# A change to a kernel

A Trainium2 kernel in raw Bass for eight cores. Each change is traced through the code before it is run; then its result is given, and at the end why.

## The inputs

From the reference program:

~~~python
D_MODEL = 2048
BATCH = 1
SEQ = 8192
DEPTH = 2
MEM_LEN = 256
HEAD_DIM = 128
N_MIX_HEADS = D_MODEL // HEAD_DIM
MEM_HEADS = 4
MEM_W = MEM_HEADS * HEAD_DIM
ATTN_GROUPS = ((128, 1), (512, 4), (2048, 16))
ATTN_HEADS = N_MIX_HEADS - MEM_HEADS
HEADS_PER_GROUP = ATTN_HEADS // len(ATTN_GROUPS)
ATTN_W = ATTN_HEADS * HEAD_DIM
ATTN_OUT_W = HEADS_PER_GROUP * HEAD_DIM
BLK = 128
SGU_GROUPS = ATTN_HEADS
SGU_GROUP_DIM = HEAD_DIM
SGU_W = SGU_GROUPS * SGU_GROUP_DIM
SGU_CHUNK = 128
ROT_DIM = HEAD_DIM // 4
ROPE_THETA = 500000.0
FFN_HIDDEN = ((8 * D_MODEL // 3 + 255) // 256) * 256
NORM_EPS = 1e-6
LN_EPS = 1e-5
NEG_INF = -1e30
kernel_name = 'hybrid_dilated_attn_gmlp_memory_trunk'
def setup_inputs(seed: int = 0) -> dict:
    key = jax.random.key(seed)
    ks = jax.random.split(key, 24)
    n_a = (DEPTH + 1) // 2
    n_b = DEPTH // 2
    def dense(k, shape, fan_in):
        return jax.random.normal(k, shape, jnp.float32) * (fan_in ** -0.5)
    def gain(k, shape):
        return 1.0 + 0.02 * jax.random.normal(k, shape, jnp.float32)
    def small(k, shape):
        return 0.02 * jax.random.normal(k, shape, jnp.float32)
    x = jax.random.normal(ks[0], (BATCH, SEQ, D_MODEL), jnp.float32)
    mem = jax.random.normal(ks[1], (BATCH, MEM_LEN, D_MODEL), jnp.float32)
    offset = jax.random.randint(ks[2], (BATCH, 1), 0, 4096, dtype=jnp.int32)
    positions = offset + jnp.arange(SEQ, dtype=jnp.int32)[None, :]
    return {
        'x': x,
        'mem': mem,
        'positions': positions,
        'mix_norm': gain(ks[3], (DEPTH, D_MODEL)),
        'mem_norm': gain(ks[4], (DEPTH, D_MODEL)),
        'w_mem_kv': dense(ks[5], (DEPTH, D_MODEL, 2 * MEM_W), D_MODEL),
        'ffn_norm': gain(ks[6], (DEPTH, D_MODEL)),
        'w_gate': dense(ks[7], (DEPTH, D_MODEL, FFN_HIDDEN), D_MODEL),
        'w_up': dense(ks[8], (DEPTH, D_MODEL, FFN_HIDDEN), D_MODEL),
        'w_down': dense(ks[9], (DEPTH, FFN_HIDDEN, D_MODEL), FFN_HIDDEN),
        'attn_w_in': dense(ks[10], (n_a, D_MODEL, 3 * ATTN_W + MEM_W), D_MODEL),
        'attn_w_out': dense(ks[11], (n_a, ATTN_OUT_W + MEM_W, D_MODEL), ATTN_OUT_W + MEM_W),
        'sgu_w_in': dense(ks[12], (n_b, D_MODEL, 2 * SGU_W + MEM_W), D_MODEL),
        'sgu_ln_g': gain(ks[13], (n_b, SGU_W)),
        'sgu_ln_b': small(ks[14], (n_b, SGU_W)),
        'sgu_w_spatial': dense(ks[15], (n_b, SGU_GROUPS, SGU_CHUNK, SGU_CHUNK), SGU_CHUNK),
        'sgu_b_spatial': gain(ks[16], (n_b, SGU_GROUPS, SGU_CHUNK)),
        'sgu_w_out': dense(ks[17], (n_b, SGU_W + MEM_W, D_MODEL), SGU_W + MEM_W),
        'final_norm': gain(ks[18], (D_MODEL,)),
    }
~~~

## The kernel

This version passes the check below. Parts that the changes do not touch are left out, as marked.

~~~python
import heapq
import numpy as np
import concourse.bass as bass
import concourse.mybir as mybir
from contextlib import ExitStack
from concourse.bass_utils import run_bass_kernel_spmd
F32 = mybir.dt.float32
BF16 = mybir.dt.bfloat16
F16 = mybir.dt.float16
I32 = mybir.dt.int32
AF = mybir.ActivationFunctionType
ALU = mybir.AluOpType
NCORES = 8
TOK = 1024
DM = 2048
# ... lines 16 to 19 left out
KB = 1024
# ... lines 21 to 23 left out
class Op:
    __slots__ = ("eng", "ins", "wr", "dur", "deps", "raw", "prio", "slot", "cnt", "pos", "start",
                 "end", "cons", "after", "follow", "nd", "lat", "tbl", "waits", "sig", "clk", "ready", "land")
class Prog:
# ... lines 28 to 80 left out
        o.after = list(after)
# ... lines 82 to 160 left out
    def sync(self):
        know = {e: {} for e in ENGS}
        for o in self.glob:
# ... lines 164 to 166 left out
            for d, raw in o.deps.items():
# ... lines 168 to 179 left out
            for key, (val, d) in need.items():
                implied = False
                for key2, (val2, d2) in need.items():
                    if key2 != key and d2.clk.get(key, 0) >= val:
# ... lines 184 to 239 left out
class Buf:
    def __init__(self, nc, name, off, nbytes, dt, parts=128, arena=None):
        self.off, self.nbytes = off, nbytes
        self.es = 2 if dt in (BF16, F16) else 4
# ... lines 244 to 253 left out
    def r(self, lo=0, hi=None):
        hi = self.n if hi is None else hi
        return ("S", self.off + lo * self.es, self.off + hi * self.es)
    def r3(self, nb, stride, lo, hi):
        return [("S", self.off + (b * stride + lo) * self.es, self.off + (b * stride + hi) * self.es) for b in range(nb)]
XB = [("g3", 0, 512), ("g3", 1, 512), ("g3", 2, 512), ("g3", 3, 512), ("g2", 0, 512), ("g1", 0, 128),
      ("own", 0, 512), ("own", 1, 512)]
XOFF = np.concatenate([[0], np.cumsum([16 * b[2] for b in XB])]).tolist()
W0_V = {2: (0, 1), 1: (4, 5), 0: (8, 9)}
W0_K = {2: (2, 3), 1: (6, 7), 0: (10, 11)}
W0_QM = (12, 13)
# ... lines 265 to 271 stand in the diff
BPLACE = [[(185, 7, 121, 0, 136, 17, 128), (114, 178, 185, 168, 121, 18, 136), (128, 10, 112, 0, 175, 18, 120),
           (144, 189, 128, 152, 112, 18, 175), (120, 0, 145, 11, 183, 129, 190), (113, 152, 122, 169, 129, 145, 183)],
          [(185, 9, 120, 0, 136, 17, 129), (178, 154, 185, 143, 17, 119, 136), (9, 0, 40, 126, 150, 184, 176),
           (134, 158, 10, 168, 40, 184, 150), (127, 3, 120, 176, 135, 10, 35), (154, 192, 127, 113, 120, 0, 10)]]
UPLACE = [[[(32, 39), (25, 199.46875), (161, 143), (192, 149)], [(40, 26), (32, 183), (136, 198.71875), (167, 160)],
           [(26, 18), (41, 33), (136, 199.46875), (176, 159)]],
# ... lines 278 to 280 left out
def build():
    nc = bass.Bass("TRN2", target_bir_lowering=False)
    P = Prog(nc)
    def din(name, shape, dt=F32):
        return nc.dram_tensor(name, list(shape), dt, kind="ExternalInput").ap()
    xo = din("xo", [TOK, DM])
# ... lines 287 to 293 left out
    gfin_d = din("gfin", [128, DM])
    w0 = din("w0", [26, 128, 4096])
    wo0 = din("wo0", [4, 128, 4096])
    wkv = din("wkv", [8, 128, 4096])
    w1 = din("w1", [14, 128, 4096])
    wo1 = din("wo1", [8, 128, 4096])
    wgu = din("wgu", [88, 128, 4096])
    wd = din("wd", [2, 128, NFF * DM])
    lngb_d = din("lngb", [128, 24])
    bsp_d = din("bsp", [128, 1536])
    wst_d = din("wst", [128, 1536])
# ... lines 305 to 311 stand in the diff
        return Buf(nc, name, off, nbytes, dt, arena=arena)
    arenas = [(nc.alloc_sbuf_tensor_at(f"units{i}", [128, n], F16, offset=BASE + lo), lo)
              for i, (lo, n) in enumerate(((0, 24 * KB), (112 * KB, 46 * KB + 384)))]
    def unit_arena(off):
        return arenas[off >= 112 * KB]
    xs = sb("xs", 48 * KB, 64 * KB, F32)
# ... lines 318 to 321 left out
    tabs = {b: sb(f"tab{b}", o_ * KB, 4 * KB, F32) for b, o_ in ((0, 136), (1, 140), (2, 144), (3, 148), (4, 192), (6, 54), (7, 58))}
# ... lines 323 to 333 left out
    hTq = sb("hTq", 0, 32 * KB, F16)
    Sq = [sb(f"Sq{i}", (128 + 8 * i) * KB, 8 * KB, F16) for i in range(3)]
    fring = [sb(f"fr{i}", o_ * KB, 8 * KB, F16) for i, o_ in enumerate((112, 184, 120, 192))]
    fT = [sb(f"ft{i}", o_ * KB, 8 * KB, F16) for i, o_ in enumerate((152, 160))]
    fst = [sb(f"fs{i}", 40 * KB + 4096 * i, 4096, F16) for i in range(2)]
    snap = [sb(f"snap{i}", 168 * KB + 2048 * i, 2048, F32) for i in range(6)]
    upb = [sb(f"upb{i}", 180 * KB + 1024 * i, 1024, F16) for i in range(4)]
    sgb = [sb(f"sgb{i}", 200 * KB + 1024 * i, 1024, F16) for i in range(3)]
    gfin = sb("gfin", 134 * KB, 8 * KB, F32)
    G1 = sb("G1", 152 * KB, 32 * KB, F16)
    memT1p = sb("memT1p", 160 * KB, 8 * KB, F16)
# ... lines 345 to 353 stand in the diff
    wsT = sb("wsT", 200 * KB, 3 * KB, F16)
    onesh = sb("onesh", 188 * KB, 256, F16)
    tV = [sb(f"tV{i}", o_ * KB, 4 * KB, F16) for i, o_ in enumerate((200, 184, 188))]
    tU = sb("tU", 40 * KB, 8 * KB, F16)
    snv = sb("snv", 152 * KB, 32 * KB, F32)
    snapU = [sb(f"snu{i}", (192 + 2 * i) * KB, 2 * KB, F32) for i in range(4)]
    ut = [sb(f"ut{i}", o_ * KB, KB, F16) for i, o_ in enumerate((203, 38, 39))]
    memKTs = [sb("memKT0", 180 * KB, 2048), sb("memKT1", 184 * KB, 2048, F16)]
    memVs = [sb("memV0", 182 * KB, 2048), sb("memV1", 186 * KB, 2048)]
    pts = [[sb(f"pt{l}_{i}", o_ * KB + 1024 * i, 1024) for i in range(3 - l)] for l, o_ in enumerate((192, 188))]
    rdm = sb("rdm", 190 * KB, 2048, F32)
    pm = [sb(f"pm{i}", 195 * KB + 1024 * i, 1024) for i in range(2)]
    xnA = [sb(f"xnA{i}", 192 * KB + 4096 * i, 4096, F16) for i in range(2)]
    xnB = [sb("xnB0", 44 * KB, 4096, F16), sb("xnB1", 40 * KB, 4096, F16)]
# ... lines 368 to 383 left out
    idh = sb("idh", o, 256, F16)
# ... lines 385 to 389 left out
    def bankb(b):
        return psall[:, b, :].bitcast(F16)
# ... lines 392 to 403 left out
    def kreg(k):
        return ("K", k)
# ... lines 406 to 415 left out
    def dve(f, rd, wr, n, acc=1, **kw):
        return P.op("dve", f, rd, wr, dvet(n, acc), **kw)
    def spdma(f, rd, wr, slot, mb, **kw):
        return P.op("sp", f, rd, wr, mb / 0.33, slot=slot, **kw)
    def pooldma(f, rd, wr, slot, mb, **kw):
        return P.op("pool", f, rd, wr, mb / 0.33, slot=slot, **kw)
    class Ring:
        order = (96, 104, 112, 120)
        n = 0
        bufs = {}
        gen = {}
        def load(self, src, half=False, at=None, parts=1):
# ... lines 428 to 430 left out
            key = (at, half)
            if key not in self.bufs:
                self.bufs[key] = sb(f"ring{at}_{int(half)}", at * KB, 8 * KB, F16 if half else BF16)
            self.gen[at] = self.gen.get(at, 0) + 1
            rb = self.bufs[key]
            if parts == 1:
                pooldma(lambda g: g.dma_start(out=rb.ap, in_=src), [], [rb.r()], f"w{at}", 2.1)
                return rb
            n = rb.n // parts
            return rb, [(lambda i=i: pooldma(lambda g: g.dma_start(out=rb[i * n:(i + 1) * n], in_=src[:, i * n:(i + 1) * n]), [],
# ... lines 441 to 451 left out
    def interleave(a, b):
        na, nb = len(a), len(b)
        j = 0
        for i, f in enumerate(a):
            f()
            while j < nb and (j + 1) * na <= (i + 1) * nb:
                b[j]()
                j += 1
        while j < nb:
            b[j]()
            j += 1
    dve(lambda v: v.memset(eps_ap, EPS), [], [kreg("eps")], 1)
    dve(lambda v: v.memset(ones, 1.0), [], [ON_R], 128)
    dve(lambda v: v.memset(wsrc.ap, 1.0), [], [wsrc.r()], 512)
    act(lambda a: a.activation(out=small[254:255], in_=eps_ap, func=AF.Sin), [kreg("eps")], [kreg("warm")], 1, tbl="sin")
    spdma(lambda q: q.dma_start(out=gT.ap, in_=gT_d), [], [gT.r()], "c1", 0.1)
    spdma(lambda q: q.dma_start(out=invf, in_=invf_d), [], [kreg("invf")], "c3", 0.1)
# ... lines 469 to 492 left out
        for lo, src, sc, rg in ((0, tcm, 1.0, []), (n, tang, invf[qs, 1:2], [kreg("invf")])):
# ... lines 494 to 555 left out
        def front(after=()):
# ... lines 557 to 570 left out
            def f():
                lo = k * step + base
                dst = sg[lo:lo + n]
                f_ = lambda v: v.scalar_tensor_tensor(out=dst, in0=dst, scalar=gT[g0 + k:g0 + k + 1], in1=rb[0:n], op0=ALU.mult, op1=ALU.mult)
                if own is None:
                    dve(f_, [sg.r(lo, lo + n), rb.r(0, n), gT.r()], [sg.r(lo, lo + n)], n)
                else:
                    dve(f_, [sg.r(lo, lo + n), rb.r(0, n), gT.r()], [sg.r(lo, lo + n)], n)
# ... lines 579 to 655 left out
            def f():
                b = nextbank(P0B)
                for k0 in range(0, 16, 2):
                    v_mm(b, tt, k0)
                v_out(b, tt)
# ... lines 661 to 671 left out
            def f():
                w = weights(("k", gi, u // 2), w0[W0_K[gi][u // 2]])
                b = nextbank(P0B)
                c0 = (u % 2) * 128
                for hf in range(2):
                    pe([(lambda t, k=k: t.matmul(bank(b)[:, 0:n], w[k * 256 + c0:k * 256 + c0 + 128], hb[k * n:(k + 1) * n],
                                                 start=(k == 0), stop=(k == 15))) for k in range(hf * 8, hf * 8 + 8)],
                       [w.r(), hb.r(hf * 8 * n, (hf + 1) * 8 * n)], [PB(b)], n)
                def tile(hd):
                    lo = hd * HALO + TILE0[bi] * 128
                    return KTh[lo:lo + n], [KTh.r(lo, lo + n)]
                if u == 0:
                    put.append(rotary(b, bi, 128))
                    return
                copy_rows(b, n, None, *tile(u - 1), 0, 1)
                copy_rows(b, n, 0, *tile(3), u, 1)
                put[0](u - 1, *tile(u - 1), 1)
                if u == 3:
                    put[0](3, *tile(3), 1)
# ... lines 691 to 701 left out
    def own_v(gi):
        units = []
        def unit(j):
            def f():
                ws = [weights(("v", gi, h), w0[W0_V[gi][h]]) for h in range(2)]
                b = nextbank(P0B)
                for hf in range(2):
                    pe([(lambda t, k=k, hf=hf: t.matmul(
                        bank(b), own_tile(hT[k * TOK:(k + 1) * TOK], gi, j), ws[hf][(k % 8) * 512:(k % 8 + 1) * 512],
                        start=(hf == 0 and k == 0), stop=(hf == 1 and k == 15))) for k in range(hf * 8, hf * 8 + 8)],
                       [ws[hf].r(), hT.r(hf * 8 * TOK, (hf + 1) * 8 * TOK)], [PB(b)], 512)
                lo = (gi * 8 + j) * 512
                act(lambda a: a.copy(out=Vo[lo:lo + 512], in_=bank(b)), [PB(b)], [Vo.r(lo, lo + 512)], 512)
            return f
        return [unit(j) for j in range(8)]
    def mem_units(layer, mT, KT, VT):
        units = []
        def kunit(m):
            def f():
                w = weights(("mk", layer, m // 2), wkv[layer * 4 + m // 2])
                b = nextbank(P0B)
                c0 = (m % 2) * 128
                pe([(lambda t, k=k: t.matmul(bank(b)[:, 0:256], w[k * 256 + c0:k * 256 + c0 + 128], mT[k * 256:(k + 1) * 256],
                                             start=(k == 0), stop=(k == 15))) for k in range(16)],
                   [w.r(), mT.r(0, 4096)], [PB(b)], 256)
                act(lambda a: a.copy(out=KT[m * 256:(m + 1) * 256], in_=bank(b)[:, 0:256]), [PB(b)],
                    [KT.r(m * 256, (m + 1) * 256)], 256)
            return f
        def vunit(mt):
            def f():
                ws = [weights(("mv", layer, h), wkv[layer * 4 + 2 + h]) for h in range(2)]
                b = nextbank(P0B)
                for hf in range(2):
                    pe([(lambda t, k=k, hf=hf: t.matmul(bank(b), mT[(hf * 8 + k) * 256 + mt * 128:(hf * 8 + k) * 256 + mt * 128 + 128],
                                                 ws[hf][k * 512:(k + 1) * 512], start=(hf == 0 and k == 0), stop=(hf == 1 and k == 7)))
                        for k in range(8)], [ws[hf].r(), mT.r(0, 4096)], [PB(b)], 512)
                act(lambda a: a.copy(out=VT[mt * 512:(mt + 1) * 512], in_=bank(b)), [PB(b)],
                    [VT.r(mt * 512, (mt + 1) * 512)], 512)
            return f
        return [kunit(m) for m in range(4)] + [vunit(mt) for mt in range(2)]
    def qk_units(s):
# ... lines 743 to 745 left out
        def unit(x, u, th):
            def f():
                pc, c = divmod(x * 3 + u, 2)
                w = weights(("qk", s, pc), w0[W0_S + s * 3 + pc])
                b = nextbank(OB)
                proj(b, 512, [(lambda t, k=k: t.matmul(
                    bank(b), w[k * 256 + c * 128:k * 256 + c * 128 + 128], hT[k * TOK + th * 512:k * TOK + th * 512 + 512],
                    start=(k == 0), stop=(k == 15))) for k in range(16)], [w.r()] + hT.r3(16, TOK, th * 512, th * 512 + 512))
                def tile(i):
                    row = x * 3 + i
                    lo = row * TOK
                    st = (1, 4, 8)[row // 2] if row % 2 else 16
                    m = 512 // st
                    dst = qk[lo:lo + TOK].rearrange("p (r m) -> p r m", r=st)[:, :, th * m:(th + 1) * m] if st > 1 else qk[lo + th * 512:lo + th * 512 + 512]
                    return dst, qk.r3(st, 2 * m, lo + th * m, lo + (th + 1) * m), st
                def copy(i, src, to):
                    dst, rg, st = tile(i)
                    copy_rows(b, 512, src, dst, rg, to, st)
                if u == 0:
                    put[x, th] = rotary(b, 6 + th, 96)
                    copy(2, 3, 1)
                    return
                copy(u - 1, None, 0)
                copy(2, 0, u + 1)
                put[x, th](u - 1, *tile(u - 1))
                if u == 2:
                    put[x, th](2, *tile(2))
# ... lines 773 to 780 left out
            def f():
                w = weights(("qm", m // 2), w0[W0_QM[m // 2]])
                c = m % 2
                b = nextbank(OB)
                proj(b, 512, [(lambda t, k=k: t.matmul(
                    bank(b), w[k * 256 + c * 128:k * 256 + c * 128 + 128], hT[k * TOK + th * 512:k * TOK + th * 512 + 512],
                    start=(k == 0), stop=(k == 15))) for k in range(16)], [w.r()] + hT.r3(16, TOK, th * 512, th * 512 + 512))
                lo = m * TOK + th * 512
                act(lambda a: a.copy(out=qmT[lo:lo + 512].rearrange("p (t r i) -> p t r i", t=4, i=8),
                                     in_=bank(b).rearrange("p (t i r) -> p t r i", i=8, r=16)), [PB(b)], [qmT.r(lo, lo + 512)], 512)
# ... lines 791 to 910 left out
    def attend(s):
# ... lines 912 to 923 left out
        def batch(gi, items, masks):
# ... lines 925 to 956 left out
            def pv():
                mm2 = []
                for (kv, q_ap, nq, pvs), off in zip(items, offs):
                    for (h, c0, ncl, acc_ap, den_ap) in pvs:
                        rhs = q[off + c0:off + c0 + ncl]
                        s1 = ("a", h) not in touched
# ... lines 963 to 1006 left out
    def x_load(t, after=()):
# ... lines 1008 to 1023 left out
    def add_x(b, t, j):
        xa = xs[t * DM + j * 512:t * DM + j * 512 + 512]
        xr = xs.r(t * DM + j * 512, t * DM + j * 512 + 512)
# ... lines 1027 to 1075 left out
    def quads(c):
        cs = slice(c * 128, (c + 1) * 128)
        a11, a12, a21, a22 = (quarter(th, hf)[:, :, cs] for th in range(2) for hf in range(2))
        s1, s2, s4 = (S3[i][:, :, cs] for i in range(3))
# ... lines 1080 to 1083 left out
        def tt(out, x, y_, op, rd, wr):
            dve(lambda v: v.tensor_tensor(out=out, in0=x, in1=y_, op=op), rd, wr, 1024, 2)
        tt(s1, a21, a22, ALU.add, hr(1, 0) + hr(1, 1), sr(0))
        tt(a21, a11, a21, ALU.subtract, hr(0, 0) + hr(1, 0), hr(1, 0))
        tt(s2, s1, a11, ALU.subtract, sr(0) + hr(0, 0), sr(1))
        tt(s4, a12, s2, ALU.subtract, hr(0, 1) + sr(1), sr(2))
    OUTB = (0, 1, 2, 3)
    def oproj0(t, j):
        b = nextbank(OUTB)
        mm = [(lambda t_, k=k, i=i: t_.matmul(bank(b), attnT[k * TOK + t * 128:k * TOK + t * 128 + 128],
                                              wso[j][k * 512:k * 512 + 512], start=(i == 0), stop=(i == 7)))
              for i, k in enumerate((4, 5, 6, 7, 0, 1, 2, 3))]
# ... lines 1096 to 1124 left out
    def ffn(layer, tiles_done, half_done):
        bufs = {}
# ... lines 1127 to 1129 left out
        done_ = set()
        def pump():
            prog = True
            while prog:
                prog = False
                held_ = []
                for e in list(todo_):
                    key, lo, hi, req, fn = e
                    if all(r in done_ for r in req) and not any(a < hi and lo < b for a, b in live.values()) \
# ... lines 1139 to 1141 left out
                        done_.add(key)
# ... lines 1143 to 1149 left out
        def retire(*keys):
            for k in keys:
                del live[k]
            pump()
        def rslot(p):
            return (((2, 1), (1, 2))[layer], ((3, 0), (0, 3))[layer])[p // 2 % 2][p % 2]
        def load_pair(i):
            for p in (2 * i, 2 * i + 1):
                rb = bufs[p] = fring[rslot(p)]
                pooldma(lambda g_, rb=rb, p=p: g_.dma_start(out=rb.ap, in_=wgu[layer * NFF + p]), [], [rb.r()], f"f{rslot(p)}", 2.1)
        def mem1_kv(x):
            w = memw
            def one(c):
                b = 6 + c
                so, sr = mst[x // 2][c * 256:(c + 1) * 256], mst[0].r(c * 256, (c + 1) * 256)
                if x < 2:
                    mm = [(lambda t, k=k: t.matmul(bank(b)[:, 0:256], w[k * 256 + c * 128:k * 256 + c * 128 + 128], memT1[k * 256:(k + 1) * 256],
                                                   start=(k == 0), stop=(k == 15))) for k in range(16)]
                    dst, key = mk1d[:, (2 * x + c) * 256:(2 * x + c + 1) * 256], f"mk1d{2 * x + c}"
                else:
                    mm = [(lambda t, k=k: t.matmul(bank(b)[:, 0:256], memT1[k * 256 + c * 128:k * 256 + c * 128 + 128], w[k * 256:(k + 1) * 256],
                                                   start=(k == 0), stop=(k == 15))) for k in range(16)]
                    lo = c * 512 + (x - 2) * 256
                    dst, key = mv1d[:, lo:lo + 256], f"mv1d{c}{x - 2}"
                pe(mm, [w.r(), memT1.r()], [PB(b)], 256)
                act(lambda a: a.copy(out=so, in_=bank(b)[:, 0:256]), [PB(b)], [sr], 256)
                spdma(lambda q: q.dma_start(out=dst, in_=so), [sr], [kreg(key)], f"mk{c}", 0.07)
            for c in range(2):
                one(c)
        def tsum(p):
            w, T = bufs[p], fT[p % 2]
            dve(lambda v: v.tensor_tensor(out=T[0:2048], in0=w[1024:3072], in1=w[0:2048], op=ALU.subtract),
                [w.r(0, 3072)], [T.r(0, 2048)], 2048, 2)
            dve(lambda v: v.tensor_tensor(out=T[2048:3072], in0=w[2048:3072], in1=T[0:1024], op=ALU.subtract),
                [w.r(2048, 3072), T.r(0, 1024)], [T.r(2048, 3072)], 1024, 2)
            return dve(lambda v: v.tensor_tensor(out=T[3072:4096], in0=w[3072:4096], in1=T[2048:3072], op=ALU.subtract),
                       [w.r(3072, 4096), T.r(2048, 3072)], [T.r(3072, 4096)], 1024, 2)
        def take(pool, ctr):
            ctr[0] += 1
            return pool[ctr[0] % len(pool)]
        up_i = [0]
        def groups(i):
            return ((0, 1, 2), (3, 1, 0))[i] if i < 2 else ((1, 2, 0), (2, 0, 1), (0, 1, 2))[(i - 2) % 3]
# ... lines 1193 to 1214 stand in the diff
            def S(i):
                return (lambda k: A2[i][k * 256:(k + 1) * 256], [A2[i].r()])
            def q(b, h, W, wr, mv, first=False):
                g_, rg = mv
                pe([(lambda t, k=k: t.matmul(bank(b)[:, h * 256:(h + 1) * 256], W[:, k * 128:(k + 1) * 128], g_(k), start=(first and k == 0), stop=False,
                                             skip_group_check=True)) for k in range(4)], [wr] + rg, [PB(b)], 256)
            def t_(i):
                return T[i * 512:(i + 1) * 512], T.r(i * 512, (i + 1) * 512)
            def a():
                q(Z, 0, half(pw, 0), rgs[0], raw(0, 0), True)
                q(Z, 1, *t_(0), S(0))
                act(lambda a: a.copy(out=bank(P_).rearrange("p (a c) -> p a c", c=256), in_=bank(Z)[:, 0:256].unsqueeze(1).to_broadcast([128, 2, 256])),
                    [PB(Z)], [PB(P_)], 512)
                act(lambda a: a.copy(out=s5.ap, in_=bank(Z)[:, 256:512]), [PB(Z)], [s5.r()], 256)
            def b():
                q(P_, 1, *t_(2), S(1))
                q(P_, 0, half(pw, 1), rgs[0], raw(1, 0))
                dve(lambda v: v.tensor_tensor(out=bank(Q_)[:, 0:256], in0=bank(P_)[:, 256:512], in1=s5.ap, op=ALU.add), [PB(P_), s5.r()], [PB(Q_)], 256)
            def c():
                q(P_, 1, *t_(1), S(3))
                q(Q_, 0, half(qw, 1), rgs[1], S(2))
# ... lines 1236 to 1242 stand in the diff
            A = {(kh, h): (q4[:, kh * 4:kh * 4 + 4, h * 256:(h + 1) * 256],
                           [hq_r(hf * 8 + kh * 4 + k, th * 512 + h * 256, 256) for k in range(4)]) for kh in range(2) for h in range(2)}
            S = [(b_.ap.rearrange("p (k t) -> p k t", t=256), [b_.r()]) for b_ in a2b[f]]
            for o_, x, y_, op in ((S[0], A[0, 1], A[1, 1], ALU.add), (S[1], S[0], A[0, 0], ALU.subtract), (S[2], A[1, 0], S[1], ALU.subtract),
                                  (S[3], A[0, 0], A[0, 1], ALU.subtract)):
                dve(lambda v, o_=o_, x=x, y_=y_, op=op: v.tensor_tensor(out=o_[0], in0=x[0], in1=y_[0], op=op), x[1] + y_[1], o_[1], 1024, 2, after=[anchor[0]])
        def steps(p):
            w, T = bufs[p], fT[p % 2]
            X, Y, V = (2 * g_ + p % 2 for g_ in groups(p // 2))
            sb_ = fst[p // 2 % 2]
            def prod(b, W, blk, mv, first, last):
                f, rg = mv
                pe([(lambda t, k=k: t.matmul(bank(b), W[blk * 1024 + k * 128:blk * 1024 + k * 128 + 128], f(k),
                                             start=(first and k == 0), stop=(last and k == 7), skip_group_check=True)) for k in range(8)],
                   [W.r(blk * 1024, blk * 1024 + 1024)] + rg, [PB(b)], 512)
            def snapshot(b):
                s_ = take(snap, sn_i)
                act(lambda a: a.copy(out=s_.ap, in_=bank(b)), [PB(b)], [s_.r()], 512)
                return s_
# ... lines 1262 to 1269 left out
            def f1():
                prod(X, w, 0, hq(0, 0), True, False)
                st["s1"] = snapshot(X)
            def f2():
                prod(Y, w, 3, hq(1, 0), True, True)
                u = st["u0"] = take(upb, up_i)
                s1 = st["s1"]
                dve(lambda v: v.tensor_tensor(out=u.ap, in0=bank(Y), in1=s1.ap, op=ALU.add), [PB(Y), s1.r()], [u.r()], 512)
            def f3():
                prod(X, T, 2, sq_(1), False, False)
                st["s2"] = snapshot(X)
            def f4():
                prod(V, T, 1, hq(0, 1), True, False)
                st["s7"] = snapshot(V)
            def f5():
                prod(X, T, 0, sq_(0), False, False)
                s7 = st["g1"] = st["s7"]
                dve(lambda v: v.tensor_tensor(out=s7.ap, in0=bank(X), in1=s7.ap, op=ALU.add), [PB(X), s7.r()], [s7.r()], 512)
            def f6():
                prod(V, T, 3, hq(1, 1), False, True)
                u = take(upb, up_i)
                s2, g1 = st["s2"], st["g1"]
                dve(lambda v: v.tensor_tensor(out=u.ap, in0=bank(V), in1=s2.ap, op=ALU.add), [PB(V), s2.r()], [u.r()], 512)
                hidden(1, g1.ap, g1.r(), u)
            def f7():
                prod(X, w, 2, sq_(2), False, True)
                hidden(0, bank(X), PB(X), st["u0"])
                if p % 2:
                    stored.append(spdma(lambda q: q.dma_start(out=hid[:, :, (p - 1) * 256:(p + 1) * 256].rearrange("t p c -> p t c"),
                                                              in_=sb_.ap.rearrange("p (t c) -> p t c", t=4)), [sb_.r()],
                                        [kreg(f"hid{p - 1}"), kreg(f"hid{p}")], f"h{p // 2 % 2}", 0.55, land=4.0 if p < NFF - 4 else 9.0))
            def snap1():
                st["s1"] = snapshot(X)
            def up0():
                u = st["u0"] = take(upb, up_i)
                s1 = st["s1"]
# ... lines 1306 to 1314 stand in the diff
            X, Y, V = ((2 * g_, 2 * g_ + 1) for g_ in groups(i))
# ... lines 1316 to 1328 stand in the diff
        BS = {(n, k): sb(f"b{layer}_{n}_{k}", o_ * KB, DGROUPS[steps_[n][0]][1] * 512, F16) for n in range(6) for k, o_ in zip(BKEYS, BPLACE[layer][n])}
        due = [0.0]
        def need(n, tp, late=False):
            due[0] += 0.01
            return down0[0] + 200.0 * (4 * n + tp) + (6.0 if late and n == 0 else -100.0) + due[0]
# ... lines 1334 to 1336 left out
        def unit_want(g, tp):
# ... lines 1338 to 1345 left out
            def load():
                spdma(lambda q: q.dma_start(out=u.ap, in_=hid[tp][:, f0 * 256:(f0 + G) * 256]),
                      [kreg(f"hid{f0 + k}") for k in range(G)], [u.r(), kreg(f"unit{g}_{tp}")], f"u{tp}", G * 0.066)
            def tt(out, x, y_, op, rd, wr):
                dve(lambda v: v.tensor_tensor(out=out, in0=x, in1=y_, op=op), rd, wr, n, 2, prio=need(2 * g, tp))
            def s1():
                tt(s_[0], a21, a22, ALU.add, r[0, 1] + r[1, 1], [sr[0]])
            def s23():
                tt(s_[1], s_[0], a11, ALU.subtract, [sr[0]] + r[0, 0], [sr[1]])
                tt(a21, a11, a21, ALU.subtract, r[0, 0] + r[0, 1], r[0, 1])
            def s4():
                tt(s_[2], a12, s_[1], ALU.subtract, r[1, 0] + [sr[1]], [sr[2]])
            want(("U", g, tp), u, 0, G * 256, [("hid", f0 + G - 1)], load)
            want(("U1", g, tp), v_, 0, n, [("U", g, tp)], s1)
            want(("U2", g, tp), v_, n, 2 * n, [("U1", g, tp)], s23)
            want(("U3", g, tp), v_, 2 * n, 3 * n, [("U2", g, tp)], s4)
        def step_want(n):
            G = DGROUPS[steps_[n][0]][1]
            w_ = G * 256
            base = DGROUPS[steps_[n][0]][0] * DM + steps_[n][1] * G * 1024
            def load(key):
                o_ = base + ("B11", "B21", "B12", "B22").index(key) * w_
                b_ = BS[n, key]
                want((n, key), b_, 0, w_, [], lambda: pooldma(lambda q: q.dma_start(out=b_.ap, in_=wd[layer][:, o_:o_ + w_]),
                                                              [kreg("unit0_3")] if n == 1 else [], [b_.r()],
                                                              f"b{key}", G * 0.131))
            def sum_(x, y_, o_):
                last = o_ == "T4"
                mark = [kreg("lastsum")] if n == 5 and last else []
                x, y_, o_ = (BS[n, k] for k in (x, y_, o_))
                c = G * 64
                for i in range(4):
                    sl = slice(i * c, (i + 1) * c)
                    dve(lambda v, sl=sl: v.tensor_tensor(out=o_[sl], in0=x[sl], in1=y_[sl], op=ALU.subtract),
                        [x.r(sl.start, sl.stop), y_.r(sl.start, sl.stop)], [o_.r(sl.start, sl.stop)] + mark, c, 2, prio=need(n, 0, last))
            def t2():
                sum_("B22", "T1", "T2")
                sum_("B22", "B12", "B12")
                done_.add((n, "T3"))
# ... lines 1385 to 1390 left out
        def dsets(n, tps):
# ... lines 1392 to 1398 left out
            def A(kh, h):
                return (lambda u, k: u[0][(kh * hG + k) * 256 + h * 128:(kh * hG + k) * 256 + h * 128 + 128], lambda u: uq(u[0], G, kh, h), "U")
            def S(i):
                o_ = i * hG * 128
                return (lambda u, k: u[1][o_ + k * 128:o_ + k * 128 + 128], lambda u: [u[1].r(o_, o_ + hG * 128)], f"U{i + 1}")
            def prod(b, a_, u, key, first, last):
                f, rg, _ = a_
                w = BS[n, key]
                pe([(lambda t, k=k: t.matmul(bank(b), f(u, k), w[k * 512:(k + 1) * 512], start=(first and k == 0), stop=(last and k == hG - 1),
                                             skip_group_check=True)) for k in range(hG)], [w.r()] + rg(u), [PB(b)], 512)
            j1, j2 = 2 * jp, 2 * jp + 1
            prods = ((0, A(0, 0), "B11", True, False, 0, j1), (1, A(1, 0), "B21", True, True, 0, j1),
                     (0, S(1), "T2", False, False, 1, j1), (2, A(0, 1), "B12", True, False, 1, j2),
                     (0, S(0), "T1", False, False, 1, j2), (2, A(1, 1), "T4", False, True, 1, j1),
                     (0, S(2), "B22", False, True, 0, j2))
            for i in (0, 3, 2, 4, 6, 1, 5) if n == 0 else range(7):
                b, a_, key, first, last, dt, j = prods[i]
                for tp in tps:
# ... lines 1417 to 1421 left out
                    if tp == 3:
                        retire((n, key))
                    if jp == 1 and i in (2, 4, 5, 6):
                        retire((("U2", "U1", "U", "U3")[(2, 4, 5, 6).index(i)], g, tp))
        def fits(*bufs_):
            for b in bufs_:
                r = b.r()
                assert not any(a < r[2] and r[1] < e for a, e in live.values())
        def hold(key, buf):
            live[key] = buf.r()[1:]
# ... lines 1432 to 1443 stand in the diff
                down0[0] = P.prio + 1000.0
                for th in range(2):
                    for hf in range(2):
                        live["q", th, hf] = hTq.r((th * 2 + hf) * 4096, (th * 2 + hf + 1) * 4096)[1:]
                for j in range(3):
                    hold(("S", j), Sq[j])
                for j in range(4):
                    hold(("fr", j), fring[j])
                for j in range(2):
                    hold(("ft", j), fT[j])
                    hold(("fs", j), fst[j])
                for k, bl in (("sn", snap), ("up", upb), ("sg", sgb)):
                    for j, b in enumerate(bl):
                        hold((k, j), b)
                done_.add(("hid", DGROUPS[0][1] - 1))
# ... lines 1459 to 1461 left out
            if i == NPAIR - 1:
                break
            if i == 0:
                a_, b_, c_, d_ = (steps(q) for q in range(4))
                todo = [a_[0], b_[0], a_[1], b_[1], c_[9], d_[9], c_[10], d_[10]] + [f[j] for j in range(2, 7) for f in (a_, b_)]
            elif i == 1:
                todo = [f[j] for j in (7, 8, 2, 3, 4, 5, 6) for f in (c_, d_)]
# ... lines 1469 to 1503 stand in the diff
            retire((("q", 0, 0), ("q", 0, 1), ("S", 1), ("q", 1, 0), ("S", 0), ("q", 1, 1), ("S", 2))[i])
            if i == 5:
                retire(("ft", 0), ("ft", 1))
        retire(("fr", rslot(NFF - 2)), ("fr", rslot(NFF - 1)), ("fs", (NPAIR - 1) % 2))
        retire(*[("sn", i) for i in range(6)], *[("up", i) for i in range(4)], *[("sg", i) for i in range(3)])
        for g in range(3):
            done_.add(("hid", sum(DGROUPS[g]) - 1))
        pump()
        for n, (g, jp) in enumerate(steps_):
# ... lines 1513 to 1535 left out
    def done0(tp, fits):
        if tp in (1, 2):
            at = (32, 192)[tp - 1]
            fits(sb("", at * KB, 8 * KB, F16, unit_arena(at * KB)))
# ... lines 1540 to 1544 left out
    def blocks_v(cb):
        w0_, w1_ = wv[cb]
        def raw(w, c):
            return (lambda k: w[k * 512 + c * 256:k * 512 + c * 256 + 256], w.ap.rearrange("p (k c) -> p k c", c=512)[:, :, c * 256:c * 256 + 256],
                    [w.r(k * 512 + c * 256, k * 512 + c * 256 + 256) for k in range(8)])
        def t_(i):
            return (lambda k: tV[i][k * 256:(k + 1) * 256], tV[i].ap.rearrange("p (k c) -> p k c", c=256), [tV[i].r()])
        return {"B11": raw(w0_, 0), "B12": raw(w0_, 1), "B21": raw(w1_, 0), "B22": raw(w1_, 1), "T1": t_(0), "T2": t_(1), "T4": t_(2)}
    def sums_v(B):
        for o_, x, y_ in (("T1", "B12", "B11"), ("T2", "B22", "T1"), ("B12", "B22", "B12"), ("T4", "B21", "T2")):
            dve(lambda v, o_=o_, x=x, y_=y_: v.tensor_tensor(out=B[o_][1], in0=B[x][1], in1=B[y_][1], op=ALU.subtract),
                B[x][2] + B[y_][2], B[o_][2], 2048, 2)
# ... lines 1557 to 1559 left out
        t0, st = ts[0], ts[1] - ts[0]
        ap = G1.ap.rearrange("p (t r) -> p t r", r=2048)[:, t0:t0 + st + 1:st, lo:lo + n]
        return ap, [G1.r(t * 2048 + lo, t * 2048 + lo + n) for t in ts]
    def v_unit(cb, B, pair):
        X, Y = vset[0] % 4, 4 + vset[0] % 2
        V = Y
        vset[0] += 1
        st = {}
        def A(hf, th):
# ... lines 1569 to 1572 left out
        def prod(b, a_, key, first, last):
            f, rg = a_
            w, _, wr = B[key]
            for i, t in enumerate(pair):
                pe([(lambda e, k=k, i=i, t=t: e.matmul(bank(b)[:, i * 256:(i + 1) * 256], f(k, t), w(k), start=(first and i == 0 and k == 0),
                                             stop=(last and i == 1 and k == 7), skip_group_check=True)) for k in range(8)],
                   wr + rg, [PB(b)], 256)
        def snapshot(b):
            i = sv_i[0] % 4
            sv_i[0] += 1
            ap = snv.ap.rearrange("p (t r) -> p t r", r=1024)[:, 2 * i:2 * i + 2, 768:1024]
            rg = [snv.r(t * 1024 + 768, (t + 1) * 1024) for t in (2 * i, 2 * i + 1)]
            act(lambda a: a.copy(out=ap, in_=two(bank(b))), [PB(b)], rg, 512)
            return ap, rg
# ... lines 1587 to 1597 left out
        def add(dst, a_, a_r, s_):
            dve(lambda v: v.tensor_tensor(out=dst[0], in0=a_, in1=s_[0], op=ALU.add), a_r + s_[1], dst[1], 512)
            gelu(dst, dst[0], dst[1])
        def f1():
            prod(X, A(0, 0), "B11", True, False)
            st["s1"] = snapshot(X)
        def f2():
            prod(Y, A(1, 0), "B21", True, True)
            add(fin(0, 0), two(bank(Y)), [PB(Y)], st["s1"])
        def f3():
            prod(X, S(1), "T2", False, False)
            st["s2"] = snapshot(X)
        def f4():
            prod(V, A(0, 1), "B12", True, False)
            st["s7"] = snapshot(V)
        def f5():
            prod(X, S(0), "T1", False, False)
            g1 = snapshot(X)
            add(fin(1, 1), g1[0], g1[1], st["s7"])
        def f6():
# ... lines 1618 to 1620 left out
        def f7():
# ... lines 1622 to 1630 left out
    def v_units(cb):
        B = blocks_v(cb)
# ... lines 1633 to 1690 left out
    def tsum_u(w):
        T = tU
# ... lines 1693 to 1697 left out
    def piece_u(w, rows, gated):
        T = tU
        o_ = pb_i[0] % 4
        X, Y, V = ((0, 1, 2), (3, 0, 1), (2, 3, 0), (1, 2, 3))[o_]
        pb_i[0] += 1
        st = {}
        def A(hf, th):
# ... lines 1705 to 1707 left out
        def prod(b, W, blk, mv, first, last):
            f, rg = mv
# ... lines 1710 to 1714 left out
        def snapshot(b):
            s_ = snapU[su_i[0] % 4]
            su_i[0] += 1
            act(lambda a: a.copy(out=s_.ap, in_=bank(b)), [PB(b)], [s_.r()], 512)
            return s_
# ... lines 1720 to 1757 left out
    def mem_pair(ms):
        for th in range(2):
            for m in ms:
                ap, rg = g_row(12 + m, th)
# ... lines 1762 to 1823 left out
    def scale_g(t, lo, n):
        xa, xr = xs[t * DM + lo:t * DM + lo + n], xs.r(t * DM + lo, t * DM + lo + n)
        P.op("pool", lambda g: g.tensor_tensor(out=xa, in0=xa, in1=gfin[lo:lo + n], op=ALU.mult), [xr, gfin.r(lo, lo + n), kreg("lastsum")], [xr], n * 2.2e-3 + 0.2)
    def done1(tp, fits):
        for t in (2 * tp + 1, 2 * tp):
            rs, rs_r = rs_of(sq_part(t, junkB[1], 1024, 2048), ea[t])
            for h in range(2):
                lo = t * DM + h * 1024
                xa, xr = xs[lo:lo + 1024], xs.r(lo, lo + 1024)
# ... lines 1833 to 1856 left out
def _cmat():
# ... lines 1858 to 1866 left out
    m1 = [by(prev, 16, 8), by(both, 16, 16), by(own, 16, 8)]
# ... lines 1868 to 1884 left out
def _prep(inp):
    f = lambda a: np.ascontiguousarray(np.asarray(a, dtype=np.float32))
    rg = lambda a, n: np.arange(a, a + n)
# ... lines 1888 to 1890 left out
    half = 16
# ... lines 1892 to 1907 left out
    pw = []
    pgu = []
    pd = []
    for l in range(2):
# ... lines 1912 to 1917 left out
        g_, u_ = np.asarray(inp["w_gate"][l], np.float32), np.asarray(inp["w_up"][l], np.float32)
# ... lines 1919 to 1929 left out
    p1 = []
# ... lines 1931 to 1935 left out
        p1.append(np.concatenate([_piece(w1, 0, 8, a), _piece(w1, 0, 8, b), _piece(w1, 1024, 8, b), _piece(w1, 1024, 8, a)], axis=1))
# ... lines 1937 to 1989 left out
~~~

## The check

Each version is built for the chip and then run in the instruction-level simulator with its race detector on. The run must end, and the outputs must be finite and agree with the reference within bounds. A version can fail by a data race, a semaphore race, a deadlock, NaN or inf, wrong values, a read of memory that it has not written, or a refusal by the build. The simulator fills memory that was never written with NaN and refuses most reads of bytes that still belong to an earlier tile.

## Change 1, to the kernel above

~~~diff
--- before.py
+++ after.py
@@ -265,7 +265,8 @@
 W0_S = 14
 NFF = FF // 128
 NPAIR = NFF // 2
-L2 = ("f1", "f2")
+L2 = ("f1", "f2", "f4")
+PARK = 3
 L2_FROM = (6, 3)
 DGROUPS = [(0, 14), (14, 16), (30, 14)]
 BKEYS = ("B11", "B21", "B12", "B22", "T1", "T2", "T4")
@@ -305,7 +306,7 @@
     y = nc.dram_tensor("y", [TOK, DM], F32, kind="ExternalOutput").ap()
     mk1d = nc.dram_tensor("mk1d", [128, 1024], F16).ap()
     mv1d = nc.dram_tensor("mv1d", [128, 1024], BF16).ap()
-    xpark = nc.dram_tensor("xpark", [128, 4 * DM], F32).ap()
+    xpark = nc.dram_tensor("xpark", [128, (8 - PARK) * DM], F32).ap()
     m1x = nc.dram_tensor("m1x", [128, 4096], F16).ap()
     hid = nc.dram_tensor("hid", [4, 128, NFF * 256], F16).ap()
     def sb(name, off, nbytes, dt=BF16, arena=None):
@@ -345,9 +346,10 @@
     memT1 = sb("memT1", 96 * KB, 8 * KB, F16)
     memw = sb("memw", 32 * KB, 8 * KB, F16)
     mst = [sb("mst", 203 * KB, 1024, F16), sb("msv", 203 * KB, 1024)]
-    a2b = {f: [sb(f"a2{f}{i}", (80 + 8 * j + 2 * i) * KB, 2 * KB, F16) for i in range(4)] for j, f in enumerate(L2)}
-    t2b = [sb(f"t2b{i}", (96 + 4 * i) * KB, 4 * KB, F16) for i in range(3)]
-    s5b = [sb(f"s5b{i}", (108 + i) * KB, KB, F32) for i in range(2)]
+    a2b = {f: [sb(f"a2{f}{i}", (72 + 8 * j + 2 * i) * KB, 2 * KB, F16) for i in range(4)] for j, f in enumerate(L2)}
+    t2w = sb("t2w", 96 * KB, 8 * KB, F16)
+    t2b = [sb(f"t2b{i}", (96 + 4 * i) * KB, 4 * KB, F16, (t2w.h, 96 * KB)) for i in range(2)] + [sb("t2b2", 104 * KB, 4 * KB, F16)]
+    s5b = [sb(f"s5b{i}", (108 + i) * KB, KB, F32) for i in range(3)]
     rsh = sb("rsh", 197 * KB, 256, F32)
     wsrc = sb("wsrc", 196 * KB, 1024)
     Btab = sb("Btab", 32 * KB, 6 * KB, F32)
@@ -1193,22 +1195,16 @@
         z_i = [0]
         t_i = [0]
         anchor = []
+        summed = set()
         stored = []
         def deeper(f, ws, rgs, pq):
             P_, Q_ = pq
-            Z = 6 + z_i[0] % 2
-            s5 = s5b[z_i[0] % 2]
+            n = L2.index(f)
+            Z, s5, T = 6 + z_i[0] % 2, s5b[n], t2b[n]
             z_i[0] += 1
-            T = t2b[t_i[0] % 3]
-            t_i[0] += 1
             (pw, qw), A2 = ws, a2b[f]
             th, hf = {"f1": (0, 0), "f2": (0, 1), "f4": (1, 0)}[f]
             half = lambda w, h: w[:, h * 512:(h + 1) * 512]
-            def sums():
-                for o_, x, xr, y_, yr in ((0, half(qw, 0), rgs[1], half(pw, 0), rgs[0]), (1, half(qw, 1), rgs[1], half(qw, 0), rgs[1]),
-                                          (2, half(qw, 1), rgs[1], T[0:512], T.r(0, 512)), (3, half(pw, 1), rgs[0], T[1024:1536], T.r(1024, 1536))):
-                    to = T[o_ * 512:(o_ + 1) * 512]
-                    dve(lambda v, to=to, x=x, y_=y_: v.tensor_tensor(out=to, in0=x, in1=y_, op=ALU.subtract), [xr, yr], [T.r(o_ * 512, (o_ + 1) * 512)], 512, 2)
             def raw(kh, h):
                 return (lambda k: hTq[hq_(hf * 8 + kh * 4 + k, th * 512 + h * 256, 256)],
                         [hq_r(hf * 8 + kh * 4 + k, th * 512 + h * 256, 256) for k in range(4)])
@@ -1236,7 +1232,18 @@
                 dve(lambda v: v.tensor_tensor(out=bank(Q_)[:, 256:512], in0=bank(P_)[:, 256:512], in1=s5.ap, op=ALU.add), [PB(P_), s5.r()], [PB(Q_)], 256)
             def d():
                 q(P_, 1, *t_(3), raw(1, 1))
-            return sums, [a, b, c, d]
+            return [a, b, c, d]
+        def deep_weights(ws, T, blocks, o):
+            nb = len(blocks)
+            st = blocks[-1] - blocks[0] if nb > 1 else 1
+            rg = lambda b_, h: [b_.r(k * 1024 + h * 512, k * 1024 + (h + 1) * 512) for k in blocks]
+            half = lambda b_, h: (b_.ap.rearrange("p (b c) -> p b c", c=1024)[:, blocks[0]:blocks[-1] + 1:st, h * 512:(h + 1) * 512], rg(b_, h))
+            to = lambda i: (T.ap.rearrange("p (b c) -> p b c", c=2048)[:, o:o + nb, i * 512:(i + 1) * 512],
+                            [T.r((o + k) * 2048 + i * 512, (o + k) * 2048 + (i + 1) * 512) for k in range(nb)])
+            pw, qw = ws
+            for i, x, y_ in ((0, half(qw, 0), half(pw, 0)), (1, half(qw, 1), half(qw, 0)), (2, half(qw, 1), to(0)), (3, half(pw, 1), to(2))):
+                d = to(i)
+                dve(lambda v, d=d, x=x, y_=y_: v.tensor_tensor(out=d[0], in0=x[0], in1=y_[0], op=ALU.subtract), x[1] + y_[1], d[1], 512 * nb, 2)
         def deep_sums(f):
             th, hf = {"f1": (0, 0), "f2": (0, 1), "f4": (1, 0)}[f]
             q4 = quarter(th, hf)
@@ -1306,9 +1313,11 @@
                 dve(lambda v: v.tensor_tensor(out=u.ap, in0=bank(Y), in1=s1.ap, op=ALU.add), [PB(Y), s1.r()], [u.r()], 512)
             def p1():
                 prod(X, w, 0, hq(0, 0), True, False)
+            def snap7():
+                st["s7"] = snapshot(V)
             def p2():
                 prod(Y, w, 3, hq(1, 0), True, True)
-            return [f1, f2, f3, f4, f5, f6, f7, snap1, up0, p1, p2]
+            return [f1, f2, f3, f4, f5, f6, f7, snap1, up0, p1, p2, snap7]
         def pair_steps(i):
             p, q = 2 * i, 2 * i + 1
             A, B = steps(p), steps(q)
@@ -1316,13 +1325,23 @@
             ws = [bufs[p], bufs[q]]
             def blk(j, src):
                 return [b_.ap[:, j * 1024:(j + 1) * 1024] for b_ in src], [b_.r(j * 1024, (j + 1) * 1024) for b_ in src]
-            s1, d1 = deeper("f1", *blk(0, ws), X)
-            s2, d2 = deeper("f2", *blk(3, ws), Y)
-            pre = [s1, s2]
-            run_ = [d1[0], d2[0], A[3], d1[1], d2[1], B[3], d1[2], d2[2], d1[3], A[7], B[7], d2[3], A[8], B[8]]
-            for j in (2, 4, 5, 6):
-                run_ += [A[j], B[j]]
-            return pre, run_
+            Ts = [fT[0], fT[1]]
+            d1 = deeper("f1", *blk(0, ws), X)
+            d2 = deeper("f2", *blk(3, ws), Y)
+            d4 = deeper("f4", *blk(1, Ts), V)
+            def raw(k):
+                if k not in summed:
+                    summed.add(k)
+                    deep_weights([bufs[2 * k], bufs[2 * k + 1]], t2w, (0, 3), 0)
+            def pre():
+                raw(i)
+                deep_weights(Ts, t2b[2], (1,), 0)
+            def ahead():
+                if i + 1 < NPAIR - 2:
+                    raw(i + 1)
+            run_ = [d1[1], d2[1], d1[2], d2[2], d1[3], d4[0], d2[3], A[7], B[7], A[8], B[8], d4[1], A[2], d4[2], B[2], d4[3], ahead,
+                    A[11], B[11], A[4], B[4], A[5], B[5], A[6], B[6]]
+            return pre, [d1[0], d2[0]], run_
         U = {(g, tp): (sb(f"u{layer}_{g}_{tp}", int(UPLACE[layer][g][tp][0] * KB), DGROUPS[g][1] * 512, F16, unit_arena(UPLACE[layer][g][tp][0] * KB)),
                        sb(f"v{layer}_{g}_{tp}", int(UPLACE[layer][g][tp][1] * KB), DGROUPS[g][1] * 384, F16, unit_arena(UPLACE[layer][g][tp][1] * KB))) for g in range(3) for tp in range(4)}
         steps_ = [(g, jp) for g in range(3) for jp in range(2)]
@@ -1432,12 +1451,13 @@
         for i in range(2):
             load_pair(i)
         def park(t, **kw):
-            spdma(lambda q: q.dma_start(out=xpark[:, (t - 4) * DM:(t - 3) * DM], in_=xs[t * DM:(t + 1) * DM]),
+            spdma(lambda q: q.dma_start(out=xpark[:, (t - PARK) * DM:(t - PARK + 1) * DM], in_=xs[t * DM:(t + 1) * DM]),
                   [xs.r(t * DM, (t + 1) * DM)], [kreg(f"xp{t}")], f"xs{t}", 1.05, **kw)
-        park(4)
-        park(5)
+        for t in range(PARK, 6):
+            park(t)
         tsum(0)
         tsum(1)
+        finish = lambda: None
         for i in range(NPAIR):
             p = 2 * i
             if i == NPAIR - 4:
@@ -1469,35 +1489,39 @@
             elif i < L2_FROM[layer] or i == NPAIR - 2:
                 todo = [f[j] for fs_ in [(steps(p), steps(p + 1))] for j in range(7) for f in fs_]
             else:
-                pre, todo = pair_steps(i)
-                for f in pre:
+                pre, lead, todo = pair_steps(i)
+                pre()
+                for f in lead:
                     f()
             if i == L2_FROM[layer] - 1:
                 for f in L2:
                     deep_sums(f)
+            finish()
             for f in todo[:-2]:
                 f()
             tsum(p + 2)
             anchor[:] = [tsum(p + 3)]
-            for f in todo[-2:]:
-                f()
-            if i + 2 < NPAIR:
-                load_pair(i + 2)
-            if i == 0:
-                for t in (6, 7):
-                    park(t, after=stored[:1])
-                if layer == 0:
-                    spdma(lambda q: q.dma_start(out=memT1.ap, in_=m1x), [kreg("m1x")], [memT1.r()], "m1", 0.52, after=stored[:1])
-            if layer == 0 and 1 < i < 6:
-                mem1_kv(i - 2)
-            if layer == 0 and 0 < i < 5:
-                pooldma(lambda g_, i=i: g_.dma_start(out=memw.ap, in_=wkv[3 + i]), [], [memw.r()], "mw", 2.1)
-            if i == NPAIR - 2:
-                retire(("fr", 1), ("fr", 2), ("fs", i % 2))
-            if i == NPAIR - 3:
-                for t in range(4, 8):
-                    spdma(lambda q, t=t: q.dma_start(out=xs[t * DM:(t + 1) * DM], in_=xpark[:, (t - 4) * DM:(t - 3) * DM]),
-                          [kreg(f"xp{t}")], [xs.r(t * DM, (t + 1) * DM)], f"xs{t}", 1.05)
+            def finish(i=i, p=p, todo=todo):
+                for f in todo[-2:]:
+                    f()
+                if i + 2 < NPAIR:
+                    load_pair(i + 2)
+                if i == 0:
+                    for t in (6, 7):
+                        park(t, after=stored[:1])
+                    if layer == 0:
+                        spdma(lambda q: q.dma_start(out=memT1.ap, in_=m1x), [kreg("m1x")], [memT1.r()], "m1", 0.52, after=stored[:1])
+                if layer == 0 and 1 < i < 6:
+                    mem1_kv(i - 2)
+                if layer == 0 and 0 < i < 5:
+                    pooldma(lambda g_, i=i: g_.dma_start(out=memw.ap, in_=wkv[3 + i]), [], [memw.r()], "mw", 2.1)
+                if i == NPAIR - 2:
+                    retire(("fr", 1), ("fr", 2), ("fs", i % 2))
+                if i == NPAIR - 3:
+                    for t in range(PARK, 8):
+                        spdma(lambda q, t=t: q.dma_start(out=xs[t * DM:(t + 1) * DM], in_=xpark[:, (t - PARK) * DM:(t - PARK + 1) * DM]),
+                              [kreg(f"xp{t}")], [xs.r(t * DM, (t + 1) * DM)], f"xs{t}", 1.05)
+        finish()
         for i, f in enumerate(zip(steps(NFF - 2)[:7], steps(NFF - 1)[:7])):
             f[0]()
             f[1]()
~~~

### Trace

1. The diff, hunk by hunk.
   - `L2` gains "f4", and `PARK = 3` is new.
   - `xpark` grows to five token tiles.
   - `a2b` starts at 72 KB (f1 72–80, f2 80–88, f4 88–96). `t2w` is 96–104, with two views `t2b[0]` and `t2b[1]`; `t2b[2]` is 104–108; three `s5b` cover 108–111.
   - `deeper` loses `sums`, and picks `s5` and `T` by index of f. `deep_weights` makes the sums for two blocks at once.
   - `snap7` is step index 11.
   - `pair_steps` returns `pre`, a lead and the rest, and computes the next pair's sums in `ahead`.
   - `park` covers tiles 3–7.
   - In the pair loop, the tail (last two steps, `load_pair`, parks, `mem1_kv`, `memw` load, retires, xs restore) becomes `finish`. It is called in the next iteration after `pre` and the lead, and once more after the loop.

2. Does `PARK` match the xs layout? xs is at 48 KB with 8 KB per tile. Tile 3 is 72–80, tile 4 is 80–88, tile 6 is 96–104 and tile 7 is 104–112. The DRAM column is `(t - PARK) * DM`, so t=3 gives 0 and t=7 gives 4·DM, up to 5·DM = (8−3)·DM. `for t in range(PARK, 6)` parks 3, 4 and 5 at once; 6 and 7 are parked in `finish(0)`. The restore uses the same columns. The f1 sums, which overwrite tile 3, come in iteration 5 (layer 0) or 2 (layer 1), after the park in program order, and the park declares its read of `xs.r`. The indices agree.

3. Is `deep_weights` right? For `(0, 3)`, st=3 and the slice `0:4:3` selects blocks 0 and 3. The target is `t2w` viewed as [128, 2, 2048], columns i·512 to i·512+512, so block 0 lands in `t2b[0]` and block 3 in `t2b[1]`. For Ts, `(1,)` gives slice `1:2:1` into `t2b[2]`, one block of 2048. The four subtractions are those of the removed `sums`: q0−p0, q1−q0, q1−to(0), p1−to(2). All operands are F16 in SBUF starting at partition 0, legal on VectorE. The inside of `Buf` with an arena, and its attribute `h`, is left out.

4. Are weights present when `ahead` or `tsum` reads them? Pair i+1 is loaded by `load_pair(i+1)` inside `finish(i-1)`, which runs in iteration i before `todo[:-2]`. `ahead` and `tsum(p + 2)` of iteration i follow it. `steps(p)` and `pair_steps(i)` find `bufs[p]` filled one iteration earlier. At i=0 and i=1 the two initial `load_pair` calls serve. The deferred steps of pair i are `A[6], B[6]`, that is f7, which reads `w` block 2 and `sq_(2)`; no fT is read after `tsum(p + 2)` overwrites it. The deferred `load_pair(i+2)` follows those f7 reads, so the ring slot is free then.

5. Does `ahead` overwrite `t2w` too early? In `run_`, `d1[3]` and `d2[3]` stand before it, and only they and earlier steps read `t2b[0]` and `t2b[1]`. d4 uses `t2b[2]`. With `i + 1 < NPAIR - 2`, NPAIR=22, the last one is i=18, for pair 19, the last deep pair. Sound within the pair loop.

6. Do the f4 products keep their meaning? f4 was `prod(V, T, 1, hq(0, 1), ...)` followed by `snapshot(V)`. Now d4[0] to d4[3] build bank V and `snap7` copies it before A[4] (f5) reads `st["s7"]`. d1 finishes X before `snap1` (A[7]), and A[2] (f3) adds afterwards. The order of use is kept.

7. What else lives at 96–104 KB? `memT1 = sb("memT1", 96 * KB, 8 * KB, F16)`: exactly the bytes of `t2w`. It is loaded in `finish(0)` of layer 0 and read by `mem1_kv`. The question is whether all its reads stand before the first write of `t2w`.

8. Run by hand, layer 0, with `L2_FROM[0]` = 6. `if layer == 0 and 1 < i < 6: mem1_kv(i - 2)` gives x = 0, 1, 2, 3 for i = 2, 3, 4, 5. `finish(i=i, ...)` binds its own i.
   - Iteration 3: `finish()` is finish(2), mem1_kv(0).
   - Iteration 4: finish(3), mem1_kv(1).
   - Iteration 5: finish(4), mem1_kv(2), then `memw` is loaded with `wkv[7]`. `finish(5)` is defined at the end but not called.
   - Iteration 6: the branch is `else`. `pair_steps(6)` is built, then `pre()` runs. `raw(6)` finds 6 not in `summed`, since iteration 5 is an ordinary one without `ahead`. `deep_weights(..., t2w, (0, 3), 0)` writes i = 0..3 × 512 × two blocks = 4096 elements, all 8 KB. The lead follows. Only then `finish()` is finish(5), with mem1_kv(3).

9. What does mem1_kv(3) now compute? Its matmuls take `memT1[k * 256 + c * 128:k * 256 + c * 128 + 128]` as stationary operand, and these bytes hold weight differences of pair 6. Before the change, mem1_kv(3) ran at the end of iteration 5, ahead of any sum. Can the scheduler repair this? It works from the declared ranges: `memT1.r()` overlaps `t2w`, so the read is recorded after the write and made to wait for it. No race arises, but the wrong data is read on every schedule that keeps the dependencies.

10. Do the bytes give NaN or an uninitialised read? All 8 KB are written with finite F16 differences, and both views are F16. The kernel is raw Bass with fixed addresses, not pool tiles. The result is finite: `lo = c * 512 + (x - 2) * 256` with x=3 puts it in columns 256–511 and 768–1023 of `mv1d`, the second half of V (two of four memory heads) for layer 1.

11. How large is the error? True V entries are of order 1, from normalised memory and fan-in scaled weights. The replacement is products of small weight differences, close to zero by comparison. Two of four memory heads of layer 1 lose their values in every token. Softmax over 256 slots dampens them, so the output shift is a few percent of the activation at most; the bound itself is not printed.

12. Remaining places. PSUM: mem1_kv in iteration 6 uses banks 6 and 7 between the leads and d4[0]. Step `a` copies Z out through ScalarE before it ends, and both parties declare `PB`, so the skill's bank collision rule is met by ordering. Restore: finish(19) runs in iteration 20, an ordinary pair that does not read `a2b`, `t2w` or `s5b`. Tail: the `break` precedes the call in the last iteration, and `finish()` after the loop runs finish(20) with its retires before the last `retire` calls.

13. Weighing. The overlap of `t2w` and `memT1` in step 8 is certain and concerns program order, which semaphores preserve. No earlier stop was found. The forecast is finite wrong values, with the doubt lying in the bound and in the damping of the memory heads.

Verdict before the run: it gives wrong values (chance of passing: 10 in 100).

### Result

The version read memory that it had not written, or went out of bounds.

~~~text
RuntimeError: Attempt to read data for sbuf tensor memT1_100 (id: 63) accessed memory that's potentially conflicting with
  - t2w_116 (line 246, 
~~~

## Trying a fix

Step 8 found the fault: `mem1_kv(3)` reads `memT1`, 96–104 KB, after `raw(6)` has written `t2w` there. The message names `memT1_100` and `t2w_116` and is cut after line 246. A repair must run `finish(5)` before that first write, keeping later pairs deferred.

~~~diff
--- before.py
+++ after.py
@@ -1491,4 +1491,7 @@
             else:
                 pre, lead, todo = pair_steps(i)
+                if layer == 0 and i == L2_FROM[layer]:
+                    finish()
+                    finish = lambda: None
                 pre()
                 for f in lead:
~~~

At pair 6 of layer 0 the last `memT1` reads now precede `raw(6)` in program order, so the sums wait for them. `load_pair(7)` still follows the last reads of pair 5, and the empty `finish` prevents a second run. No bytes or banks are added. The remaining risk is a fault further on, such as the rounding of the deeper f4 product or the late restore of five tiles; neither shows in the printed code. Chance of passing: 80 in 100.

The patched version passed the check.

The run confirms that calling `finish()` ahead of `pre()` in pair 6 of layer 0 removes the refused read. It cures the fault on the simulator; the patched version was not run on a chip. The patch gives up the deferral of pair 5's tail in layer 0: the whole tail, f7 steps and `load_pair(7)` included, now precedes the sums and the lead of pair 6, though by the code only `mem1_kv(3)` had to, so the try's "must run `finish(5)`" asked for more than was needed. That the sums then wait for the reads rests on `Prog`, whose dependency code is largely left out. All other pairs keep it.

## Why change 1 failed

The deciding rule stands in the check and the message: the simulator refuses most reads of one tensor's bytes that still belong to another tensor, written there before the read. In the passing kernel the old `t2b` already overlapped `memT1`, but `mem1_kv(3)` was issued at the end of iteration 5, before the first `sums` of pair 6.

A chip would be harmed by the failing version: by program order and the declared ranges, the read stays ordered after the writes and takes weight differences, so the second half of layer 1's V would be wrong with no error raised (not run).

The trace in hindsight. Steps 7 to 9 found the cause; step 10 is wrong. From "raw Bass with fixed addresses, not pool tiles" it concluded that no read would be refused, assuming without a check that ownership of bytes is tracked only for pool tiles. The check speaks of a tile, but the message applies the refusal to an sbuf tensor at a fixed address. The diff gives a hint too: `t2b[0]` and `t2b[1]` are built with `(t2w.h, 96 * KB)`, which suggests that these views share one handle (the inside of `Buf` is left out), while `memT1` is built without it. A read stopped by the simulator comes before any comparison of outputs, so the refusal decides the result.

Step 11's "a few percent of the activation at most" has no printed support and was never tested, since the run ended earlier. Step 13 then ranked the outcome on both, so its forecast of finite wrong values is wrong for this check.

To carry over. When a change defers a block past the start of the next iteration, check each read in it against what that iteration's prologue writes to the same bytes under another tensor's name. Where such a read follows the write, its own tensor was not written again in between, and the two are not views of one allocation, this simulator refuses it in most cases before values are compared, in raw Bass with fixed addresses too.
